# A change to a kernel

A Trainium2 kernel in Tile. Each change is traced through the code before it is run; then its result is given, and at the end why.

## The inputs

From the reference program:

~~~python
D_MODEL = 1024
BATCH = 1
SEQ = 256
DEPTH = 1
GRID_W = 64
CTX_LEN = 256
ATT_HEADS = 8
ATT_KV_HEADS = 2
ATT_GROUP = ATT_HEADS // ATT_KV_HEADS
ATT_HEAD_DIM = 64
ATT_WIDTH = ATT_HEADS * ATT_HEAD_DIM
ATT_KV_WIDTH = ATT_KV_HEADS * ATT_HEAD_DIM
WINDOW = 128
BLOCK = 128
ROPE_BASE = 10000.0
HG_WIDTH = D_MODEL // 2
HG_EXPAND = 128
HG_HEADS = HG_WIDTH // HG_EXPAND
CHUNK = 64
D_FF = 2816
N_MOD = 9
IN_WIDTH = ATT_WIDTH + 2 * ATT_KV_WIDTH + 5 * HG_WIDTH + 2 * D_MODEL
EPS = 1e-6
NEG_INF = -1e30
DEPTH_2 = 2
N_AB_LAYERS = (DEPTH_2 + 1) // 2
N_C_LAYERS = DEPTH_2 // 2
RW_HEADS = 8
RW_HEAD_DIM = 64
RW_DIM = RW_HEADS * RW_HEAD_DIM
DECAY_LORA = 64
ICLR_LORA = 64
GATE_LORA = 128
RW_COLS = 3 * RW_DIM + 2 * DECAY_LORA + 2 * ICLR_LORA + GATE_LORA
RW_SPLITS = (RW_DIM, 2 * RW_DIM, 3 * RW_DIM, 3 * RW_DIM + DECAY_LORA, 3 * RW_DIM + 2 * DECAY_LORA,
             3 * RW_DIM + 2 * DECAY_LORA + ICLR_LORA, 3 * RW_DIM + 2 * DECAY_LORA + 2 * ICLR_LORA)
def setup_inputs(seed=0):
    out = dict(first_inputs(seed))
    for name, value in second_inputs(seed + 1).items():
        if name != "x":
            out[name + "_2"] = value
    return out
def setup_inputs(seed=0):
    import zlib
    import numpy as np
    out = dict(_drawn_inputs(seed))
    spreads = {}
    factors = {'norm_pre': 3.459,
     'norm_post': 3.553,
     'attn_sink': 8.0,
     'hgrn_lb_bwd': 2.862,
     'hgrn_norm': 7.136,
     'norm1_g_2': 2.855,
     'rw_w2_2': 3.354,
     'rw_ln_w_2': 3.634,
     'rw_ln_b_2': 3.663,
     'mla_g_qa_2': 6.811,
     'mla_g_kva_2': 3.649,
     'mla_g_q_2': 8.0,
     'mla_g_k_2': 8.0,
     'gqa_g_q_2': 6.496,
     'gqa_g_k_2': 8.0}
    for name, (base, spread) in spreads.items():
        noise = np.random.default_rng([zlib.crc32(name.encode()), seed]).standard_normal(out[name].shape)
        drawn = base * np.exp(spread * noise) if base else spread * noise
        out[name] = jnp.asarray(drawn.astype(out[name].dtype))
    for name, factor in factors.items():
        out[name] = (out[name] * factor).astype(out[name].dtype)
    return out
~~~

## The kernel

This version passes the check below. Parts that the changes do not touch are left out, as marked.

~~~python
import contextlib
import itertools
import math
import numpy as np
import concourse.bass as bass
import concourse.tile as tile
from concourse import mybir
F32 = mybir.dt.float32
BF16 = mybir.dt.bfloat16
F32R = mybir.dt.float32r
I32 = mybir.dt.int32
U32 = mybir.dt.uint32
AF = mybir.ActivationFunctionType
OP = mybir.AluOpType
AX = mybir.AxisListType
PSUM = bass.MemoryType.PSUM
D = 1024
T = 256
FF = 2816
EPS = 1e-6
RW = 1920
NE = 16
LDEC = -math.exp(-0.5)
WBUFS = {"raw": 4, "hi": 2}
_MIX = ("ui", "li", "ls", "win0", "win1")
def _consts():
    i = np.arange(128)
    s, t = i[:, None], i[None, :]
    same = (s // 64) == (t // 64)
# ... lines 30 to 45 left out
    m["iota"] = np.broadcast_to(t, (128, 128))
    names = [n for n in m if n not in _MIX]
    mix = np.stack([np.asarray(m[n], np.float32) for n in _MIX])
    tri = np.stack([np.asarray(m[n], np.float32) for n in names])
# ... lines 50 to 78 left out
    small = np.concatenate([16.0 - e, np.tile([4.0, 3.0, 2.0, 1.0], 1), np.zeros(12)]).astype(np.float32)
    small = np.broadcast_to(small, (128, 32)).copy()
    return names, {"k_tri": tri, "k_mix": mix, "k_lv": np.ascontiguousarray(lv, np.float32),
                   "k_hl": np.ascontiguousarray(hl, np.float32), "k_cs": cs, "k_small": small}
def _rep(ap, n, offset, cols):
    return bass.AP(tensor=ap.tensor, offset=ap.offset + offset, ap=[[0, n], [1, cols]])
class _HT:
    def __init__(self, net, nk, ntok, name, t=None):
        self.per = 1024 // ntok
        self.tiles = [[(t or net.t)(min(self.per, nk - k), ntok, dt=F32R, name=f"{name}_{z}") for k in range(0, nk, self.per)]
                      for z in "hl"]
    def part(self, z, k, c0, n):
        return self.tiles[z][k // self.per][:, k % self.per, c0:c0 + n]
    def pair(self, k, c0, n):
        return self.part(0, k, c0, n), self.part(1, k, c0, n)
    def both(self, k, nk, c0, n):
        a = k % self.per
        return [self.tiles[z][k // self.per][:, a:a + nk, c0:c0 + n] for z in (0, 1)]
class _Cat:
    def __init__(self, *parts):
        self.k = [(h, k) for h, nk in zip(parts[::2], parts[1::2]) for k in range(nk)]
    def pair(self, k, c0, n):
        h, k = self.k[k]
        return h.pair(k, c0, n)
class _Net:
    def __init__(self, tc, io, dbg=None):
        self.tc, self.nc, self.io, self.dbg = tc, tc.nc, io, dbg or {}
        self.slots = None
        self.fill = self.wx = None
        self.wn = {"raw": 0, "hi": 0}
    def pool(self, name, bufs=1, **kw):
        return self.tc.tile_pool(name=name, bufs=bufs, **kw)
    @contextlib.contextmanager
    def phase(self, name, **counts):
        with self.pool(name, reuse_waits="tile") as p:
            own = {k: (p, n) for k, n in dict(dict(q=4, b=8, f=8), **counts).items()}
            before, self.slots = self.slots, dict(dict(s=(self.small, 32), h=(self.small, 6)), **own)
            yield self.slots
            self.slots = before
    def within(self, slots, steps):
        while True:
            before, self.slots = self.slots, slots
            done = next(steps, self) is self
            self.slots = before
            if done:
                return
            yield
    def t(self, *shape, dt=F32, name="t"):
        n = int(np.prod(shape))
        for size, key in ((32, "s"), (128, "h"), (256, "q"), (520, "b"), (1024, "f")):
            if n <= size:
                p, bufs = self.slots[key]
                return p.tile([128, *shape], dt, name=name, tag="sl_" + key, bufs=bufs)
        raise ValueError(shape)
    def ht(self, nk, ntok, name, t=None):
        return _HT(self, nk, ntok, name, t)
    def rows(self, name):
        return [self.t(1024, name=f"{name}{i}") for i in range(2)]
    def acc(self, name="acc"):
        return self.ps.tile([128, 512], F32, name=name, tag="acc", bufs=4)
    def sm(self, name="sm"):
        return self.ps.tile([128, 512], F32, name=name, tag="sm", bufs=4)
    def dram(self, shape, dt, name):
        return self.tc.dram_tile(shape, dt, name=name)
    def dma(self, out, in_):
        return self.nc.sync.dma_start(out=out, in_=in_)
    def mm(self, out, lhsT, rhs, start=True, stop=True):
        self.nc.tensor.matmul(out, lhsT=lhsT, rhs=rhs, start=start, stop=stop)
    def mm3(self, out, l, r, start, stop):
        mm = self.nc.tensor.matmul
        mm(out, lhsT=l[0], rhs=r[0], start=start, stop=False)
        mm(out, lhsT=l[0], rhs=r[1], start=False, stop=False)
        mm(out, lhsT=l[1], rhs=r[0], start=False, stop=stop)
    def tr(self, out, in_):
        self.nc.tensor.transpose(out, in_, self.ident[:in_.shape[0], :in_.shape[0]])
    def act(self, out, in_, f=AF.Copy, **kw):
        self.nc.scalar.activation(out, in_, f, **kw)
    def cp(self, out, in_):
        self.nc.vector.tensor_copy(out=out, in_=in_)
    def tt(self, out, a, b, op, e=None):
        (e or self.nc.vector).tensor_tensor(out=out, in0=a, in1=b, op=op)
    def ts(self, out, a, s1, s2, op0, op1=None, e=None):
        kw = dict(op1=op1) if op1 is not None else {}
        (e or self.nc.vector).tensor_scalar(out=out, in0=a, scalar1=s1, scalar2=s2, op0=op0, **kw)
    def stt(self, out, a, s, b, op0, op1, **kw):
        self.nc.vector.scalar_tensor_tensor(out=out, in0=a, scalar=s, in1=b, op0=op0, op1=op1, **kw)
    def red(self, out, in_, op=OP.add):
        self.nc.vector.tensor_reduce(out=out, in_=in_, axis=AX.X, op=op)
    def split(self, parts, src, e=None):
        self.act(parts[0], src)
        self.tt(parts[1], src, parts[0], OP.subtract, e)
    def rsqrt(self, ss, n, eps):
        m = ss.shape[1]
        t, r = self.t(m, name="rs_t"), self.t(m, name="rs_r")
        self.ts(t, ss, 1.0 / n, eps, OP.mult, OP.add)
        self.tt(r, t, self.mhalf[:, :m], OP.pow, e=self.nc.gpsimd)
        return r
    def row_rms(self, x, n, eps=EPS):
        ss = self.t(1, name="rms_ss")
        self.act(self.junk[:, :n], x, AF.Square, accum_out=ss)
        return self.rsqrt(ss, n, eps)
    def diag(self, r):
        dg = self.t(128, name="diag")
        self.ts(dg, self.ident, r, None, OP.mult)
        return dg
    def w_pool(self, n, extra):
        self.wn[n] += 1
        base = WBUFS[n]
        if self.wx is None or self.wn[n] % (base + extra) < base:
            return self.wp, base
        return self.wx, extra
    def w_raw(self, a, b):
        p, n = self.w_pool("raw", 3)
        return p.tile([128, a, b], F32, name="w_raw", tag="w_raw", bufs=n)
    def w_split(self, raw, e=None):
        p, n = self.w_pool("hi", 1)
        parts = [p.tile([128, *raw.shape[1:]], F32R, name=f"w_{z}", tag=f"w_{z}", bufs=n) for z in ("hi", "lo")]
        self.split(parts, raw, e)
        return parts
    def w(self, ap, a, b, e=None):
        raw = self.w_raw(a, b)
        self.dma(raw, ap.rearrange("(k p) f -> p k f", p=128))
        return self.w_split(raw, e)
    def w_by(self, w, e):
        return lambda k0, kn, c0, n: self.w(w[k0 * 128:(k0 + kn) * 128, c0:c0 + n], kn, n, e)
    def w_cat(self, wg, wu):
        def load(k0, kn, c0, n):
            raw = self.w_raw(kn, 512)
            for i, w in enumerate((wg, wu)):
                self.dma(raw[:, :, i * 256:(i + 1) * 256], w[k0 * 128:(k0 + kn) * 128, :].rearrange("(k p) f -> p k f", p=128))
            return self.w_split(raw)
        return load
    def dump(self, name, ap):
        if name in self.dbg:
            self.dma(self.dbg[name], ap)
    def setup(self, es):
# ... lines 215 to 217 left out
        self.wp = es.enter_context(self.pool("wp"))
        self.small = es.enter_context(self.pool("small", reuse_waits="tile"))
        names, _ = _consts()
        tri = c.tile([128, len(names), 128], F32, name="tri")
# ... lines 222 to 224 left out
        self.ident_r = c.tile([128, 128], F32R, name="ident_r")
        self.cp(self.ident_r, self.ident)
        self.ksm = c.tile([128, 32], F32, name="ksm")
        self.dma(self.ksm, io["k_small"])
        self.mhalf = c.tile([128, 16], F32, name="mhalf")
        nc.gpsimd.memset(self.mhalf, -0.5)
        self.id64 = c.tile([128, 64], F32, name="id64")
        self.cp(self.id64[0:64], self.ident[0:64, 0:64])
        self.cp(self.id64[64:128], self.ident[64:128, 64:128])
        self.junk = c.tile([128, 1024], BF16, name="junk")
        self.rw = [c.tile([128, 8, 16], F32R, name=f"rw{z}") for z in "hl"]
        self.us_b, self.ones_b = [c.tile([128, 128], BF16, name=f"{n}_b") for n in ("us", "ones")]
        self.cp(self.us_b, self.k["us"])
        self.cp(self.ones_b, self.k["ones"])
        self.tokr = c.tile([128, 4, 2], BF16, name="tokr")
        self.vT = c.tile([128, 128], F32, name="vT")
        with self.phase("setup"):
            rw = self.t(8, 16, name="ro_w")
            self.dma(rw, io["router_w_2"].rearrange("(k p) e -> p k e", p=128))
            self.split(self.rw, rw)
            tk = self.t(4, 2, name="tk")
            nc.gpsimd.iota(tk[:, :, 0:1], pattern=[[128, 4], [0, 1]], base=0, channel_multiplier=0, allow_small_or_imprecise_dtypes=True)
            nc.gpsimd.iota(tk[:, :, 1:2], pattern=[[0, 4], [0, 1]], base=0, channel_multiplier=1, allow_small_or_imprecise_dtypes=True)
            self.cp(self.tokr, tk)
            vr = self.t(128, name="vr")
# ... lines 250 to 252 left out
            for n in ("c", "c_ctx", "c_2", "c_ctx_2", "norm_pre", "norm1_g_2", "norm2_g_2"):
                ap = io[n]
                cnt = int(np.prod(ap.tensor.shape)) // 128
                self.dma(vr[r:r + cnt, :], bass.AP(tensor=ap.tensor, offset=ap.offset, ap=[[128, cnt], [1, 128]]))
                self.vcol[n] = r
# ... lines 258 to 265 left out
    def modulating(self):
        with self.pool("adp", side="right") as self.adp:
            self.biasr = self.adp.tile([128, 512], F32, name="biasr")
            self.nc.gpsimd.memset(self.biasr, 0.0)
            self.aT = [self.adp.tile([128, 8, 32], F32, name=f"aT{i}") for i in range(2)]
            for i, a in enumerate(self.aT):
                self.nc.vector.memset(a, 0.0)
                self.cp(a[:, :, 0:2], self.vT[:, i * 16:i * 16 + 16].rearrange("p (v k) -> p k v", v=2))
            yield
    def ada(self, pool, which, w, bias, boff, ncols, tag, groups):
        rows = self.dram([2, ncols], F32, f"ada_{tag}")
        for g in range((ncols + 2047) // 2048):
# ... lines 278 to 292 left out
            m = self.adp.tile([128, 512], F32, name="ada_m", bufs=1)
# ... lines 294 to 299 left out
            t = pool.tile([128, 4, 4, 2], F32, name=f"mt_{tag}{g}")
# ... lines 301 to 303 left out
            self.cp(t, pt.rearrange("p (b c r) -> p b c r", b=4, c=4)[:, :, :, 0:2])
            groups.append((rows, t))
            yield
    def tick(self, n=1):
        for _ in range(n):
            if self.fill is not None and next(self.fill, self) is self:
                self.fill = None
    def drain(self):
        while self.fill is not None:
            self.tick()
    def pre(self, groups, jshift, jscale, v, gcol):
        def mod_T(j):
            g, s = divmod(2 * j, 4)
            return groups[g][1][:, :, s:s + 2, v].rearrange("p b c -> p c b")
        gs, sh = self.t(8, name="pre_gs"), self.t(8, name="pre_sh")
        self.cp(sh.rearrange("p (c b) -> p c b", c=2), mod_T(jshift))
        self.stt(gs.rearrange("p (c b) -> p c b", c=2), mod_T(jscale), 1.0,
                 self.vT[:, gcol:gcol + 8].rearrange("p (c b) -> p c b", c=2), OP.add, OP.mult)
        return gs, sh
    def gate(self, groups, j, v, post=None, scale=1.0, out=None):
        if out is None:
            out = self.t(1024, name="gate")
        rows = groups[0][0]
        self.dma(out, _rep(rows, 128, v * rows.shape[1] + j * 1024, 1024))
        if post is not None:
            gp = self.t(1024, name="gate_post")
            self.dma(gp, _rep(post[0], 128, post[1], 1024))
            self.stt(out, out, scale, gp, OP.mult, OP.mult)
        return out
    def norm_T(self, groups, name="h"):
        tiles, cols = [], []
        for xs, gs, sh in groups:
            c0 = len(tiles) * 128
            for x in xs:
                tiles.append((x, self.diag(self.row_rms(x, D))))
            cols.append((c0, len(tiles) * 128, gs, sh))
        n = len(tiles) * 128
        ht = self.ht(8, n, name)
        for kk in range(8):
            ps = self.sm()
            for i, (x, dg) in enumerate(tiles):
                self.mm(ps[:, i * 128:(i + 1) * 128], x[:, kk * 128:(kk + 1) * 128], dg)
            h = self.t(n, name="nt_h")
            hi, lo = ht.pair(kk, 0, n)
            for c0, c1, gs, sh in cols:
                if kk % 2:
                    self.act(h[:, c0:c1], ps[:, c0:c1], AF.Identity, scale=gs[:, kk:kk + 1], bias=sh[:, kk:kk + 1])
                else:
                    self.ts(h[:, c0:c1], ps[:, c0:c1], gs[:, kk:kk + 1], sh[:, kk:kk + 1], OP.mult, OP.add)
            if kk % 2:
                self.cp(hi, h)
                self.tt(lo, h, hi, OP.subtract)
            else:
                self.act(hi, h)
                self.tt(lo, h, hi, OP.subtract, self.nc.gpsimd)
        return ht
    def normed_to(self, x, G, y=None, base=None):
        got = {}
        def use(i, c, n, src):
            if c == 0:
                got[i] = y[i] if y else self.t(1024, name="no_y"), self.t(2, name="no_ss")
            yg, ss = got[i]
            self.act(self.junk[:, :n], src, AF.Square, accum_out=ss[:, c // 512:c // 512 + 1])
            self.tt(yg[:, c:c + n], src, G[i][:, c:c + n], OP.mult, self.nc.gpsimd if y else None)
            if c + n == D:
                u, r = self.t(1, name="no_u"), self.t(1, name="no_r")
                self.ts(u, ss[:, 0:1], D * EPS, ss[:, 1:2], OP.add, OP.add)
                self.tt(r, u, self.mhalf[:, :1], OP.pow, self.nc.gpsimd)
                self.stt(x[i], yg, r, (base or x)[i], OP.mult, OP.add)
        return use
    def gated_to(self, x, G):
        def use(i, c, n, ps):
            t = self.t(512, name="gt_t")
            self.tt(t[:, :n], ps[:, :n], G[:, c:c + n], OP.mult)
            self.tt(x[i][:, c:c + n], x[i][:, c:c + n], t[:, :n], OP.add)
        return use
    def transpose_split(self, rows, nk, name):
        ht = self.ht(nk, 256, name)
        for k2 in range(0, nk, 2):
            ps = self.sm()
            for a in range(2):
                for i in range(2):
                    self.tr(ps[:, (a * 2 + i) * 128:(a * 2 + i + 1) * 128], rows(i, k2 + a))
            self.split(ht.both(k2, 2, 0, 256), ps.rearrange("p (a t) -> p a t", a=2))
        return ht
    def proj(self, ht, toks, w, K, chunks, use, kofs=0):
        kt = K // 128
        toks = [t if isinstance(t, tuple) else (ht, t) for t in toks]
        for grp in chunks:
            ps = {}
            step = max(1, min(kt, 1024 // max(n for _, n in grp)))
            def part(k0, kn, c0, n, i, wt):
                src, tcol = toks[i]
                if k0 == 0:
                    ps[i, c0] = self.acc()
                for k in range(kn):
                    self.mm3(ps[i, c0][:, :n], src.pair(kofs + k0 + k, tcol, 128),
                             (wt[0][:, k, :], wt[1][:, k, :]), k0 + k == 0, k0 + k == kt - 1)
            for k0 in range(0, kt, step):
                kn = min(step, kt - k0)
                last = k0 + kn == kt and len(grp) == 2
                wts = []
                for c0, n in grp:
                    wts.append(w(k0, kn, c0, n) if callable(w) else self.w(w[k0 * 128:(k0 + kn) * 128, c0:c0 + n], kn, n))
                    if not last:
                        for i in range(len(toks)):
                            part(k0, kn, c0, n, i, wts[-1])
                for i in range(len(toks) if last else 0):
                    for (c0, n), wt in zip(grp, wts):
                        part(k0, kn, c0, n, i, wt)
                    for c0, n in grp:
                        use(i, c0, n, ps[i, c0])
            if len(grp) != 2:
                for c0, n in grp:
                    for i in range(len(toks)):
                        use(i, c0, n, ps[i, c0])
    def to_rows(self, y):
        def use(i, c, n, ps):
            self.cp(y[i][:, c:c + n], ps[:, :n])
        return use
    def ffn512(self, ht, w_in, w_out, y, end):
        gsz = 4
        for g0 in range(0, 22, gsz):
            fs = list(range(g0, min(22, g0 + gsz)))
            if g0 + gsz >= 22:
                use = end()
            a_t = self.ht(len(fs), 512, "f_a")
            for f0 in fs[::2]:
                pg = {}
# ... lines 433 to 476 left out
    def ffn256(self, ht, w_in, w_out, y, end):
        for g0 in range(0, 22, 4):
            fs = range(g0, min(22, g0 + 4), 2)
            if g0 == 20:
                use = end()
            ats = []
            for f in fs:
                pg = []
                for u in range(2):
                    pg.append(self.acc())
                    for a in range(2):
                        c = u * FF + (f + a) * 128
                        wt = self.w(w_in[:, c:c + 128], 8, 128, self.nc.gpsimd if a else None)
                        for k in range(8):
                            self.mm3(pg[u][:, a * 256:(a + 1) * 256], (wt[0][:, k, :], wt[1][:, k, :]), ht.pair(k, 0, 256), k == 0, k == 7)
                        yield
                s, m = self.t(512, name="f_s"), self.t(512, name="f_m")
                self.act(s, pg[0], AF.Silu)
                self.tt(m, s, pg[1], OP.mult)
                at = self.ht(2, 256, "f_a")
                self.split(at.both(0, 2, 0, 256), m.rearrange("p (f t) -> p f t", f=2))
                ats.append(at)
            if g0 == 20:
                wts = [self.w(w_out[g0 * 128:g0 * 128 + 256, dh * 512:(dh + 1) * 512], 2, 512) for dh in range(2)]
                for t in range(2):
                    for dh, wt in enumerate(wts):
                        po = self.acc()
                        for k in range(2):
                            self.mm3(po, ats[0].pair(k, t * 128, 128), (wt[0][:, k, :], wt[1][:, k, :]), k == 0, k == 1)
                        d = y[t][:, dh * 512:(dh + 1) * 512]
                        self.tt(d, d, po, OP.add)
                        use(t, dh * 512, 512, d)
                return
            for dh in range(2):
                po = [self.acc() for _ in range(2)]
                for j, f in enumerate(fs):
                    wt = self.w(w_out[f * 128:f * 128 + 256, dh * 512:(dh + 1) * 512], 2, 512)
                    for k in range(2):
                        for t in range(2):
                            self.mm3(po[t], ats[j].pair(k, t * 128, 128), (wt[0][:, k, :], wt[1][:, k, :]),
                                     j + k == 0, j == len(fs) - 1 and k == 1)
                    yield
                for t in range(2):
                    d = y[t][:, dh * 512:(dh + 1) * 512]
                    if g0 == 0:
                        self.act(d, po[t])
                    else:
                        self.tt(d, d, po[t], OP.add)
# ... lines 525 to 561 left out
    def rope(self, out, x, cs, nh, hd, view=None):
        q = hd // 4
        a, b = self.t(nh, hd, name="ro_a"), self.t(nh, hd, name="ro_b")
        self.tt(a, x, cs[:, None, 0:hd].to_broadcast([128, nh, hd]), OP.mult)
        xv = x.rearrange("p h (g s q) -> p h g s q", g=2, s=2)
        bv = b.rearrange("p h (g s q) -> p h g s q", g=2, s=2)
        sv = cs[:, None, hd:2 * hd].rearrange("p o (g s q) -> p o g s q", g=2, s=2)
        for s in range(2):
            self.tt(bv[:, :, :, s, :], xv[:, :, :, 1 - s, :], sv[:, :, :, s, :].to_broadcast([128, nh, 2, q]), OP.mult)
        view = view or (lambda z: z)
        self.tt(out, view(a), view(b), OP.add)
    def head_norm(self, x, nh, hd, gain):
        t = self.t(nh, hd, name="hn_t")
        self.act(t, x, AF.Square)
        ss = self.t(nh, name="hn_ss")
        self.red(ss, t)
        r = self.rsqrt(ss, hd, EPS)
        self.tt(x, x, r[:, :, None].to_broadcast([128, nh, hd]), OP.mult)
        self.tt(x, x, gain[:, None, :].to_broadcast([128, nh, hd]), OP.mult)
# ... lines 581 to 603 left out
    def mixer1(self, ht, end):
# ... lines 605 to 613 left out
        sq, hg, q, gs = [], [], [], {}
# ... lines 615 to 635 left out
        def gsig(i, c):
            return gs[i, c]
# ... lines 638 to 645 left out
        S = self.t(8, 128, name="hS")
# ... lines 647 to 666 left out
        def to_T(dst, rows, c0):
            for h2 in range(2):
                ps = self.sm()
                for h in range(2):
                    for i in range(2):
                        c = c0 + (2 * h2 + h) * 128
                        self.tr(ps[:, (h * 2 + i) * 128:(h * 2 + i + 1) * 128], rows[i][:, c:c + 128])
                self.act(dst[:, 2 * h2:2 * h2 + 2, :], ps.rearrange("p (h t) -> p h t", h=2))
# ... lines 675 to 703 left out
                    def half(z, u):
                        return z.rearrange("p h (n g) -> p (h n) g", g=2 * h)[:, :, u * h:(u + 1) * h]
# ... lines 706 to 764 left out
        def mask(qt):
            return (128, self.k["win0"]) if qt == 0 else (0, self.k["win1"])
# ... lines 767 to 772 left out
        def use_a(i, c, n, ps):
            self.tt(mrg[i][:, c:c + n], ps[:, :n], gsig(i, c), OP.mult)
        def use_r(i, c, n, ps):
            t = self.t(512, name="mg_t")
            self.tt(t, ps[:, :n], gsig(i, 1024 + c), OP.mult)
            self.tt(mrg[i][:, c:c + n], mrg[i][:, c:c + n], t, OP.add)
# ... lines 779 to 784 left out
    def row(self, name, off, n):
        t = self.t(n, name="row")
        self.dma(t, _rep(self.io[name], 128, off, n))
        return t
    def ab_params(self, pool):
# ... lines 790 to 802 left out
        self.lv = pool.tile([128, 24, 64], BF16, name="lv")
        self.nc.gpsimd.dma_start(out=self.lv, in_=self.io["k_lv"])
        self.pc = pool.tile([128, 96], F32, name="pc")
# ... lines 806 to 814 left out
        self.rkb = pool.tile([128, 4, 128], F32, name="rkb")
        for c in range(4):
            self.ts(self.rkb[:, c, :], self.k["bo"], self.col("rw_r_k_2", c), None, OP.mult)
    def col(self, n, j):
        c = self.pcn[n] + j
        return self.pc[:, c:c + 1]
    def proj_T(self, ht, w, kt, blocks, use):
        for j in range(0, len(blocks), 2):
            pair = blocks[j:j + 2]
            ps = self.acc()
            for a, (c0, n) in enumerate(pair):
                wt = self.w(w[:, c0:c0 + n], kt, n, self.nc.gpsimd if a else None)
                for k in range(kt):
                    self.mm3(ps[:n, a * 256:(a + 1) * 256], (wt[0][:, k, :], wt[1][:, k, :]), ht.pair(k, 0, 256), k == 0, k == kt - 1)
            use(pair, ps.rearrange("p (a t) -> p a t", a=2))
    def head_sums(self, x):
        ps = self.sm()
        for i in range(2):
            for c in range(2):
                o = i * 4 + 2 * c
                self.mm(ps[:, o:o + 2], x[:, c, i * 128:(i + 1) * 128], self.k["bo"][:, 0:128:64])
        return ps[:, :8]
    def head_spread(self, r):
        rb = self.t(8, 64, name="hs_r")
        self.cp(rb, r[:, :, None].to_broadcast([128, 8, 64]))
        ps = self.sm()
        for c in range(2):
            for i in range(2):
                h = i * 4 + 2 * c
                o = c * 256 + i * 128
                self.mm(ps[:, o:o + 128], rb[:, h:h + 2, :].rearrange("p h d -> p (h d)"), self.ident)
        return ps.rearrange("p (a t) -> p a t", a=2)
    def mixer_ab(self, ht, keep, is_x, result):
        nc, io = self.nc, self.io
        w_in = io["ab_w_in_2"][0]
        pool = nc.gpsimd
        col = self.col
        def mixed(blocks, dst):
            def use(pair, ps):
                n = len(pair)
                pp, s = self.t(2, 258, name="ab_pp"), self.t(2, 256, name="ab_s")
                pool.memset(pp[:, :, 0:258:257], 0.0)
                self.act(pp[:, :n, 1:257], ps[:, :n, :])
                self.tt(s[:, :n], pp[:, :n, 0:256], pp[:, :n, 2:258], OP.add, e=pool)
                for a, (c0, _) in enumerate(pair):
                    b = c0 // 128
                    o = dst(b)
                    self.act(o, ps[:, a, :], scale=col(("rw_mu_2", -1.0), b))
                    self.stt(o, s[:, a], col(("rw_mu_2", 0.5), b), o, OP.mult, OP.add)
            self.proj_T(ht, w_in, 8, [(128 * b, 128) for b in blocks], use)
        LO = [self.t(256, name="ab_lo") for _ in range(3)]
        mixed((12, 13, 14), lambda b: LO[b - 12])
        self.tick()
        w2, a2, g2 = [self.t(512, name="ab_lw") for _ in range(3)]
        self.dma(w2, io["rw_w2_2"][0].rearrange("d r f -> (d r) f"))
        self.dma(a2, io["rw_a2_2"][0].rearrange("d r f -> (d r) f"))
        self.dma(g2, io["rw_g2_2"][0])
        self.act(LO[0], LO[0], AF.Tanh)
        self.act(LO[2], LO[2], AF.Sigmoid)
        sg = {}
        for d in range(2):
            r = slice(64 * d, 64 * d + 64)
            b0 = self.row("rw_w0_2", d * 512, 512)
            for i in range(2):
                pz = self.acc()
                self.mm(pz, LO[0][r, i * 128:(i + 1) * 128], w2[r, :])
                sg[d, i] = self.t(512, name="ab_sg")
                self.tt(sg[d, i], pz, b0, OP.add)
                self.act(sg[d, i], sg[d, i], AF.Sigmoid)
        om = self.ht(4, 256, "ab_om")
        orw = [self.ht(2, 256, "ab_orw") for _ in range(2)]
        r0, r1 = [self.rwkv(hf, mixed, LO, sg, a2, g2, keep, is_x, orw[hf]) for hf in range(2)]
        la = self.mla(ht, keep, is_x, om)
        for g in (r0, la, r1, r0):
            next(g)
        for n, r in ((5, r0), (9, r1)):
            for j, _ in enumerate(r):
                self.tick(2)
                if j % 2 == 0 and n:
                    n -= 1
                    next(la, None)
                    self.tick(1)
        for _ in la:
            self.tick(1)
        w_out = io["ab_w_out_2"][0]
        self.proj(_Cat(om, 4, orw[0], 2, orw[1], 2), (0, 128), lambda k0, kn, c0, n: self.w(
            w_out[(k0 + 4) % 8 * 128:((k0 + 4) % 8 + kn) * 128, c0:c0 + n], kn, n), D, [[(0, 512)], [(512, 512)]], self.gated_to(*result()))
    def rwkv(self, hf, mixed, LO, sg, a2, g2, keep, is_x, orw):
        nc, lv, col = self.nc, self.lv, self.col
        pool = nc.gpsimd
        K, R, V = [self.t(2, 256, name=f"ab_{n}") for n in "KRV"]
# ... lines 906 to 926 left out
        def ch(z):
            return z.rearrange("p c (k t) -> p c k t", k=4)
# ... lines 929 to 961 left out
        def v8(z):
            return z.rearrange("p (x t) -> p x t", x=8)
        def mk(d, l, kept):
            return lv[:, 12 * kept + 6 * d + l, None, :].to_broadcast([128, 8, 64])
        GG = {}
# ... lines 967 to 1000 left out
        Y = self.t(2, 256, name="ab_Y")
        seen = set()
        heads = [(2 * c + p, slice(64 * p, 64 * p + 64), c) for c in range(2) for p in range(2)]
        def v2(z):
            return z[:, :128].rearrange("p (c t) -> p c t", c=2)
        for step in range(4):
            for d in range(2):
# ... lines 1008 to 1010 left out
                SC = self.t(4, 128, name="ab_SC")
# ... lines 1012 to 1019 left out
                UV = self.t(4, 64, name="ab_UV")
# ... lines 1021 to 1026 left out
                if not last:
                    ST = self.t(4, 64, name="ab_ST")
# ... lines 1029 to 1032 left out
                Z = keep.get(("Z", d, hf))
# ... lines 1034 to 1047 left out
                if not last:
# ... lines 1049 to 1051 left out
                    Zn = self.zp.tile([128, 2, 64], F32, name=f"ab_Z{d}{hf}", bufs=2)
# ... lines 1053 to 1097 left out
    def mla(self, ht, keep, is_x, om):
# ... lines 1099 to 1140 left out
        vv = [self.t(8, 64, name="mla_v") if is_x else self.zp.tile([128, 8, 64], F32, name=f"mla_v{i}") for i in range(2)]
        def use_q(i, c, n, ps):
            self.act(qs[i].rearrange("p h d -> p (h d)")[:, c:c + n], ps[:, :n], scale=rr[:, i, 0:1])
        def use_kv(i, c, n, ps):
            pv_ = ps.rearrange("p (h d) -> p h d", h=4)
            h0 = c // 128
            self.act(ks[i][:, h0:h0 + 4, 0:64], pv_[:, :, 0:64], scale=rr[:, i, 1:2])
            self.ts(vv[i][:, h0:h0 + 4, :], pv_[:, :, 64:128], rr[:, i, 1:2], None, OP.mult)
# ... lines 1149 to 1164 left out
        kTn = [self.t(4, 256, name="mla_kT") if is_x else self.zp.tile([128, 4, 256], F32, name=f"mla_kT{z}") for z in range(2)]
# ... lines 1166 to 1188 left out
        def k_of(h):
            if nk == 256:
                return kTn[h // 4][0:96, h % 4, :]
            if h not in keys:
                t = keys[h] = self.t(512, name="mla_kk")
                for z in range(2):
                    nc.gpsimd.tensor_copy(out=t[0:96, z * 256:(z + 1) * 256], in_=keep["kT"][z][h // 4][0:96, h % 4, :])
            return keys[h][0:96, :]
        yield from self.attend(4, lambda h, qt: qT[h // 4][0:96, h % 4, qt * 128:(qt + 1) * 128], k_of,
                    lambda h, kt: keep["v"][kt][:, h, :], nk, 96 ** -0.5, om, 0)
    def gqa(self, ht, hc, x, G):
        nc, io = self.nc, self.io
        w = io["gqa_w_in_2"][0]
# ... lines 1202 to 1207 left out
        def use(i, c, n, ps):
            pv = ps.rearrange("p (h d) -> p h d", h=8)
            if c < 1024:
                self.cp(q[i][c // 512], pv)
            else:
                self.cp(k[i], pv[:, 0:4])
                self.act(v[i], pv[:, 4:8])
# ... lines 1215 to 1223 left out
        both = [(ht, 0), (ht, 128), (hc, 0), (hc, 128)]
        def norm(xs, nh):
            ss = self.t(len(xs) * nh, name="gq_ss")
            for j, x in enumerate(xs):
                sq = self.t(nh, 64, name="gq_sq")
                self.act(sq, x, AF.Square)
                self.red(ss[:, j * nh:(j + 1) * nh], sq)
            r = self.rsqrt(ss, 64, EPS)
            for j, x in enumerate(xs):
                self.tt(x, x, r[:, j * nh:(j + 1) * nh, None].to_broadcast([128, nh, 64]), OP.mult)
# ... lines 1234 to 1269 left out
        def rows(h):
            b = 64 * ((h // 4) % 2)
            return slice(b, b + 64)
# ... lines 1273 to 1276 left out
    def route(self, ht, n, then):
# ... lines 1278 to 1288 left out
        sc, b, key = [self.t(n, 16, name="ro_s") for _ in range(3)]
        gs, sg, mx = self.t(n, 4, name="ro_gs"), self.t(n, 4, name="ro_sg"), self.t(n, name="ro_mx")
# ... lines 1291 to 1297 left out
        self.red(gs.rearrange("p t g -> p (t g)"), pr, OP.max)
        def first(oh, vals, m, order):
            kv = key[:, :, :m]
            self.red(mx, vals, OP.max)
            self.tt(kv, vals, mx[:, :, None].to_broadcast([128, n, m]), OP.is_equal)
            self.tt(kv, kv, order[:, None, :].to_broadcast([128, n, m]), OP.mult)
            self.red(mx, kv, OP.max)
            self.tt(oh, kv, mx[:, :, None].to_broadcast([128, n, m]), OP.is_equal)
# ... lines 1306 to 1323 left out
        return ohs, ws
    def gated(self, ht, toks, wg, wu, wd, use, t=None, late=False, e=None):
        t = t or self.t
        got = {}
        def use1(i, c, n, ps):
            got[i] = ps
# ... lines 1330 to 1348 left out
    def moe(self, l, xs, groups, gates, cap, full=None):
# ... lines 1350 to 1354 left out
        ht = self.norm_T(groups, "mo_ht")
# ... lines 1356 to 1390 left out
        slot = [self.t(n, dt=I32, name="mo_slot") for _ in range(2)]
# ... lines 1392 to 1419 left out
        def find_slots():
            if full is not None:
                pf = self.sm()
                for j in range(n):
                    self.mm(pf[:, :16], self.ones_b, mk[:, j, :], j == 0, j == n - 1)
                self.red(full, pf[:, :16], OP.max)
            for j in range(2):
                self.tt(ohs[j], ohs[j], rk, OP.mult)
                self.red(sf, ohs[j])
                self.cp(slot[j], sf)
        G = []
        def use_shared(i, c, w_, p):
            if not G:
                G.extend(gates(tail))
            self.gated_to(xs, G[i])(i, c, w_, p)
        shared = self.gated(ht, [i * 128 for i in range(n)], io["shared_w_gate_2"][l], io["shared_w_up_2"][l],
                            io["shared_w_down_2"][l], use_shared, late=True)
        def own(*shape, dt=F32, name="t"):
            return self.wx.tile([128, *shape], dt, name=name, bufs=4 if pick and name[:4] == "mo_e" else 2)
        t = own if nb == 1 else self.t
        ets = {}
        def tail(name, bufs):
            if self.tails is None:
                return self.t(1024, name="mo_" + name)
            return self.tails.tile([128, 1024], F32, name="mo_" + name, bufs=bufs)
        def expert(e):
            if not pick:
                ets[e] = self.ht(8, cap, "mo_e", t)
            elif e % 2 == 0:
# ... lines 1449 to 1471 left out
            def use(i, c, n_, p):
                (self.act if c else self.cp)(yr[i][:, c:c + n_], p[:, :n_])
            cols = [e % 2 * 128] if pick else [b * 128 for b in range(nb)]
            yield from self.gated(et, cols, io["moe_w_gate_2"][l, e], io["moe_w_up_2"][l, e],
                                  io["moe_w_down_2"][l, e], use, t, e=nc.gpsimd if e < NE - 2 else None)
            for b in range(nb):
# ... lines 1478 to 1487 left out
        else:
            live = [shared]
            for e in range(NE + 2):
# ... lines 1491 to 1497 left out
                for g in live[::-1]:
                    if next(g, self) is self:
                        live.remove(g)
        for _ in shared:
            pass
        for i in range(n):
            t = tail("t", 2)
            for j in range(2):
                yg = own(1024, name="mo_hg") if self.tails and i < 2 and j == 0 else tail("yg", 2)
                nc.gpsimd.indirect_dma_start(out=yg, out_offset=None, in_=yd,
                                             in_offset=bass.IndirectOffsetOnAxis(ap=slot[j][:, i:i + 1], axis=0))
# ... lines 1509 to 1512 left out
            self.tt(t, t, G[i], OP.mult)
            self.tt(xs[i], xs[i], t, OP.add)
    def run(self, out):
        nc, io = self.nc, self.io
        with contextlib.ExitStack() as es:
# ... lines 1518 to 1520 left out
            def load(n, p, name):
                ts_ = [p.tile([128, 1024], F32, name=f"{name}{i}") for i in range(2)]
                for i in range(2):
                    self.dma(ts_[i], io[n][0, i * 128:(i + 1) * 128, :])
                return ts_
# ... lines 1526 to 1528 left out
            def ada2(l, mods):
                return self.ada(mods, 1, io["ada_w_2"][l], io["ada_b_2"], l * 6 * D, 6 * D, f"b{l}", m2[l])
            with self.pool("mods1", side="right") as mods1, self.pool("rc", side="right") as rc:
                m1 = []
                ada1 = self.ada(mods1, 0, io["w_ada"][0], io["b_ada"], 0, 9 * D, "a", m1)
                n0 = self.vcol["norm_pre"]
                def pre1(j, v):
                    return self.pre(m1, 3 * j, 3 * j + 1, v, n0 + 8 * j)
                def gate1(j, v, sc):
                    return self.gate(m1, 3 * j + 2, v, (io["norm_post"], j * D), sc * math.sqrt(D))
                xc = load("ctx", rc, "xc")
                with self.modulating(), self.phase("p1", f=23, b=8):
                    while not m1:
                        next(ada1)
                    self.fill = itertools.chain(ada1, ada2(0, mods2))
                    ht = self.norm_T([(x,) + pre1(0, 0), (xc,) + pre1(0, 1)])
                    y = self.rows("y") + self.rows("yc")
                    def end():
                        G = [gate1(0, v, 0.5) for v in range(2)]
                        return self.normed_to(x + xc, [G[0], G[0], G[1], G[1]], y)
                    self.ffn512(ht, io["ffn1_w_in"][0], io["ffn1_w_out"][0], y, end)
                    self.drain()
                for i in range(2):
                    self.dump(f"x1{i}", x[i])
                    self.dump(f"c1{i}", xc[i])
                with self.phase("p2", f=16, b=22):
                    ht = self.norm_T([(x,) + pre1(1, 0), (xc,) + pre1(1, 1)])
                    for i in range(2):
                        self.dma(xc[i], io["ctx_2"][0, i * 128:(i + 1) * 128, :])
                    self.mixer1(ht, lambda: self.normed_to(x, [gate1(1, 0, 1.0)] * 2))
                    for i in range(2):
                        self.dump(f"x2{i}", x[i])
                n1, n2 = self.vcol["norm1_g_2"], self.vcol["norm2_g_2"]
                def pre2(l, j, v):
                    return self.pre(m2[l], 3 * j, 3 * j + 1, v, (n1, n2)[j] + 8 * l)
                def gate2(l, j, v, out=None):
                    return self.gate(m2[l], 3 * j + 2, v, out=out)
                keep = {}
                zp = contextlib.ExitStack()
                self.zp = zp.enter_context(self.pool("zp"))
                with self.phase("abp", b=0, f=0, q=0):
                    self.ab_params(self.zp)
                for i in range(2):
                    self.dma(save[i], x[i])
                with self.phase("p3", s=8, h=2, q=2, f=4, b=6) as p3:
                    def end():
                        G = [gate1(2, 0, 0.5)] * 2
                        base = [self.t(1024, name="x_was") for _ in range(2)]
                        for i in range(2):
                            self.dma(base[i], save[i])
                        return self.normed_to(x, G, x, base)
                    def feed():
                        ht = self.norm_T([(x,) + pre1(2, 0)])
                        yield
                        yield from self.ffn256(ht, io["ffn2_w_in"][0], io["ffn2_w_out"][0], x, end)
                    self.fill = self.within(p3, feed())
                    with self.phase("ab1", f=8, b=20, q=8):
                        self.mixer_ab(self.norm_T([(xc,) + pre2(0, 0, 1)]), keep, False, lambda: (xc, gate2(0, 0, 1)))
                        for i in range(2):
                            self.dump(f"l00{i}", xc[i])
                            self.dma(save[2 + i], xc[i])
                    self.drain()
                    for i in range(2):
                        self.dump(f"x3{i}", x[i])
            with self.modulating(), self.phase("ab0", f=13, b=23, q=9):
                self.fill = ada2(1, mods2)
                self.mixer_ab(self.norm_T([(x,) + pre2(0, 0, 0)]), keep, True, lambda: (x, gate2(0, 0, 0)))
                self.drain()
                for i in range(2):
                    self.dump(f"l01{i}", x[i])
                    self.dma(save[i], x[i])
            zp.close()
            xc = [rp.tile([128, 1024], F32, name=f"c{i}") for i in range(2)]
            for i in range(2):
                self.dma(xc[i], save[2 + i])
            full = rp.tile([128, 2], F32, name="full")
            self.rest(pre2, gate2, x, xc, out, (128, 128), full)
            with self.phase("flag"):
                m, mi = self.t(1, name="fl_m"), self.t(1, dt=I32, name="fl_i")
                self.red(m, full, OP.max)
                self.cp(mi, m)
                fullest = nc.values_load(mi[0:1, 0:1], min_val=0, max_val=4 * 128)
                with self.tc.If(fullest > 128):
                    for i, t in enumerate(x + xc):
                        self.dma(t, save[i])
                    self.rest(pre2, gate2, x, xc, out, (512, 256))
    def rest(self, pre2, gate2, x, xc, out, caps, full=None):
        u = "" if full is not None else "z"
        first = full is not None
        with (self.pool("tails", reuse_waits="tile", side="right") if first else contextlib.nullcontext()) as self.tails, \
                self.phase("mo0" + u, **(dict(f=10, b=7, q=3) if first else dict(f=24, b=6, q=3))), \
                (self.pool("wx0", reuse_waits="tile") if first else contextlib.nullcontext()) as self.wx:
            def gates(l, vs, tail):
                for v in vs:
                    g = gate2(l, 1, v, tail("G", len(vs)))
                    yield g
                    yield g
            self.moe(0, x + xc, [(x,) + pre2(0, 1, 0), (xc,) + pre2(0, 1, 1)], lambda tail: gates(0, (0, 1), tail), caps[0],
                     full[:, 0:1] if full is not None else None)
            for i in range(2):
                self.dump(f"m0x{i}", x[i])
                self.dump(f"m0c{i}", xc[i])
        self.wx = self.tails = None
        with self.phase("gq" + u, f=17, b=14, q=16):
            with self.tc.high_priority(offset=100):
                ht = self.norm_T([(x,) + pre2(1, 0, 0)])
            self.gqa(ht, self.norm_T([(xc,) + pre2(1, 0, 1)]), x, gate2(1, 0, 0))
            for i in range(2):
                self.dump(f"l1{i}", x[i])
        with self.phase("mo1" + u, **(dict(f=9, b=10) if first else dict(f=18, b=6))), \
                (self.pool("wx1", reuse_waits="tile") if first else contextlib.nullcontext()) as self.wx:
            self.moe(1, x, [(x,) + pre2(1, 1, 0)], lambda tail: gates(1, (0,), tail), caps[1], full[:, 1:2] if full is not None else None)
        self.wx = None
        for i in range(2):
            self.dma(out[0, i * 128:(i + 1) * 128, :], x[i])
_INS = ["x", "c", "ctx", "c_ctx", "w_ada", "b_ada", "norm_pre", "norm_post", "ffn1_w_in", "ffn1_w_out",
        "ffn2_w_in", "ffn2_w_out", "mix_w_in", "attn_sink", "hgrn_lb_fwd", "hgrn_lb_bwd", "hgrn_norm",
        "w_o_attn", "w_o_hgrn", "w_out", "c_2", "ctx_2", "c_ctx_2", "ada_w_2", "ada_b_2", "norm1_g_2",
        "norm2_g_2", "ab_w_in_2", "ab_w_out_2", "rw_mu_2", "rw_w0_2", "rw_w2_2", "rw_a0_2", "rw_a2_2",
        "rw_k_k_2", "rw_k_a_2", "rw_r_k_2", "rw_g2_2", "rw_ln_w_2", "rw_ln_b_2", "mla_g_qa_2",
        "mla_w_q_up_2", "mla_g_kva_2", "mla_w_kv_up_2", "mla_g_q_2", "mla_g_k_2", "gqa_w_in_2",
        "gqa_w_out_2", "gqa_g_q_2", "gqa_g_k_2", "router_w_2", "router_b_2", "moe_w_gate_2", "moe_w_up_2",
        "moe_w_down_2", "shared_w_gate_2", "shared_w_up_2", "shared_w_down_2"]
def kernel(**inputs):
    import concourse.bacc as bacc
    from concourse.bass_utils import run_bass_kernel_spmd
    nc = bacc.Bacc("TRN2", target_bir_lowering=False, num_devices=1)
    arrays, io = {}, {}
    data = {n: np.ascontiguousarray(inputs[n]) for n in _INS}
    data.update(_consts()[1])
    for name, a in data.items():
        arrays[f"in_{name}"] = a
        io[name] = nc.dram_tensor(f"in_{name}", a.shape, mybir.dt.from_np(a.dtype), kind="ExternalInput").ap()
    out = nc.dram_tensor("out_0", (1, T, D), F32, kind="ExternalOutput").ap()
    with tile.TileContext(nc, schedule_with_timeline_sim=True) as tc:
        _Net(tc, io).run(out)
    r = run_bass_kernel_spmd(nc, [arrays], core_ids=[0])
    return r.results[0]["out_0"]
~~~

## The check

Each version is built for the chip and then run in the instruction-level simulator with its race detector on. The run must end, and the outputs must be finite and agree with the reference within bounds. A version can fail by a data race, a semaphore race, a deadlock, NaN or inf, wrong values, a read of memory that it has not written, or a refusal by the build. The simulator fills memory that was never written with NaN and refuses most reads of bytes that still belong to an earlier tile. Tile gives a tile its slot at its first write; tiles of one tag take their slots in the order in which the code first writes them, while other ready work may be reordered; a deadlock over slots is found when the kernel is built.

## Change 1, to the kernel above

~~~diff
--- before.py
+++ after.py
@@ -111,8 +111,9 @@
     @contextlib.contextmanager
     def phase(self, name, **counts):
         with self.pool(name, reuse_waits="tile") as p:
-            own = {k: (p, n) for k, n in dict(dict(q=4, b=8, f=8), **counts).items()}
-            before, self.slots = self.slots, dict(dict(s=(self.small, 32), h=(self.small, 6)), **own)
+            own = {k: (p, n, "sl_" + k) for k, n in dict(dict(q=4, b=8, f=8), **counts).items()}
+            small = dict(s=(self.small, 24, "sl_s"), h=(self.small, 3, "sl_h"), n_s=(self.small, 12, "sl_ns"), n_h=(self.small, 4, "sl_nh"))
+            before, self.slots = self.slots, dict(small, **own)
             yield self.slots
             self.slots = before
     def within(self, slots, steps):
@@ -127,8 +128,8 @@
         n = int(np.prod(shape))
         for size, key in ((32, "s"), (128, "h"), (256, "q"), (520, "b"), (1024, "f")):
             if n <= size:
-                p, bufs = self.slots[key]
-                return p.tile([128, *shape], dt, name=name, tag="sl_" + key, bufs=bufs)
+                p, bufs, tag = self.slots[key]
+                return p.tile([128, *shape], dt, name=name, tag=tag, bufs=bufs)
         raise ValueError(shape)
     def ht(self, nk, ntok, name, t=None):
         return _HT(self, nk, ntok, name, t)
@@ -332,11 +333,15 @@
         return out
     def norm_T(self, groups, name="h"):
         tiles, cols = [], []
-        for xs, gs, sh in groups:
+        before = self.slots
+        if "s" not in before or before["s"][0] is self.small:
+            self.slots = dict(before, s=before["n_s"], h=before["n_h"])
+        for xs, mod in groups:
             c0 = len(tiles) * 128
             for x in xs:
                 tiles.append((x, self.diag(self.row_rms(x, D))))
-            cols.append((c0, len(tiles) * 128, gs, sh))
+            cols.append((c0, len(tiles) * 128, *mod()))
+        self.slots = before
         n = len(tiles) * 128
         ht = self.ht(8, n, name)
         for kk in range(8):
@@ -1541,7 +1546,7 @@
                     while not m1:
                         next(ada1)
                     self.fill = itertools.chain(ada1, ada2(0, mods2))
-                    ht = self.norm_T([(x,) + pre1(0, 0), (xc,) + pre1(0, 1)])
+                    ht = self.norm_T([(x, lambda: pre1(0, 0)), (xc, lambda: pre1(0, 1))])
                     y = self.rows("y") + self.rows("yc")
                     def end():
                         G = [gate1(0, v, 0.5) for v in range(2)]
@@ -1552,7 +1557,7 @@
                     self.dump(f"x1{i}", x[i])
                     self.dump(f"c1{i}", xc[i])
                 with self.phase("p2", f=16, b=22):
-                    ht = self.norm_T([(x,) + pre1(1, 0), (xc,) + pre1(1, 1)])
+                    ht = self.norm_T([(x, lambda: pre1(1, 0)), (xc, lambda: pre1(1, 1))])
                     for i in range(2):
                         self.dma(xc[i], io["ctx_2"][0, i * 128:(i + 1) * 128, :])
                     self.mixer1(ht, lambda: self.normed_to(x, [gate1(1, 0, 1.0)] * 2))
@@ -1578,12 +1583,12 @@
                             self.dma(base[i], save[i])
                         return self.normed_to(x, G, x, base)
                     def feed():
-                        ht = self.norm_T([(x,) + pre1(2, 0)])
+                        ht = self.norm_T([(x, lambda: pre1(2, 0))])
                         yield
                         yield from self.ffn256(ht, io["ffn2_w_in"][0], io["ffn2_w_out"][0], x, end)
                     self.fill = self.within(p3, feed())
                     with self.phase("ab1", f=8, b=20, q=8):
-                        self.mixer_ab(self.norm_T([(xc,) + pre2(0, 0, 1)]), keep, False, lambda: (xc, gate2(0, 0, 1)))
+                        self.mixer_ab(self.norm_T([(xc, lambda: pre2(0, 0, 1))]), keep, False, lambda: (xc, gate2(0, 0, 1)))
                         for i in range(2):
                             self.dump(f"l00{i}", xc[i])
                             self.dma(save[2 + i], xc[i])
@@ -1592,7 +1597,7 @@
                         self.dump(f"x3{i}", x[i])
             with self.modulating(), self.phase("ab0", f=13, b=23, q=9):
                 self.fill = ada2(1, mods2)
-                self.mixer_ab(self.norm_T([(x,) + pre2(0, 0, 0)]), keep, True, lambda: (x, gate2(0, 0, 0)))
+                self.mixer_ab(self.norm_T([(x, lambda: pre2(0, 0, 0))]), keep, True, lambda: (x, gate2(0, 0, 0)))
                 self.drain()
                 for i in range(2):
                     self.dump(f"l01{i}", x[i])
@@ -1623,7 +1628,7 @@
                     g = gate2(l, 1, v, tail("G", len(vs)))
                     yield g
                     yield g
-            self.moe(0, x + xc, [(x,) + pre2(0, 1, 0), (xc,) + pre2(0, 1, 1)], lambda tail: gates(0, (0, 1), tail), caps[0],
+            self.moe(0, x + xc, [(x, lambda: pre2(0, 1, 0)), (xc, lambda: pre2(0, 1, 1))], lambda tail: gates(0, (0, 1), tail), caps[0],
                      full[:, 0:1] if full is not None else None)
             for i in range(2):
                 self.dump(f"m0x{i}", x[i])
@@ -1631,13 +1636,13 @@
         self.wx = self.tails = None
         with self.phase("gq" + u, f=17, b=14, q=16):
             with self.tc.high_priority(offset=100):
-                ht = self.norm_T([(x,) + pre2(1, 0, 0)])
-            self.gqa(ht, self.norm_T([(xc,) + pre2(1, 0, 1)]), x, gate2(1, 0, 0))
+                ht = self.norm_T([(x, lambda: pre2(1, 0, 0))])
+            self.gqa(ht, self.norm_T([(xc, lambda: pre2(1, 0, 1))]), x, gate2(1, 0, 0))
             for i in range(2):
                 self.dump(f"l1{i}", x[i])
         with self.phase("mo1" + u, **(dict(f=9, b=10) if first else dict(f=18, b=6))), \
                 (self.pool("wx1", reuse_waits="tile") if first else contextlib.nullcontext()) as self.wx:
-            self.moe(1, x, [(x,) + pre2(1, 1, 0)], lambda tail: gates(1, (0,), tail), caps[1], full[:, 1:2] if full is not None else None)
+            self.moe(1, x, [(x, lambda: pre2(1, 1, 0))], lambda tail: gates(1, (0,), tail), caps[1], full[:, 1:2] if full is not None else None)
         self.wx = None
         for i in range(2):
             self.dma(out[0, i * 128:(i + 1) * 128, :], x[i])
~~~

### Trace

1. The hunks, in order.
 - `phase`: each slot entry becomes (pool, bufs, tag). In `self.small`, `sl_s` goes from 32 to 24 and `sl_h` from 6 to 3. New tags are `sl_ns` (12) and `sl_nh` (4).
 - `t`: unpacks three fields and uses the stored tag.
 - `norm_T`: swaps `s` and `h` to the new entries for the statistics, diagonals and modulation columns, calls `mod()` after the row statistics, then restores the slots.
 - Calls in p1, p2, feed, ab1, ab0, mo0, gq and mo1: an eager `pre` tuple becomes a lambda.
 - No PSUM tag, hand-written semaphore or index changes.

2. Does every slot entry have three fields? `own` is built as `(p, n, "sl_" + k)` and all four `small` entries carry a tag. `within` passes the p3 dictionary through whole. The printed unpacking in `t` matches, so this closes.

3. Does p3 keep its own small slots? Its counts give `s=8, h=2` from pool `p`, and `dict(small, **own)` lets these win. In `norm_T`, `before["s"][0] is self.small` is false, so no swap happens. Two rows need two `diag` tiles in h=2. The s requests are 3 + 3 + 2 = 8 for 8 slots. There is no yield between swap and restore, so a fill step cannot see borrowed slots.

4. Is 12 enough for `sl_ns` with four rows?
 - Row 0 takes `rms_ss`, `rs_t`, `rs_r` (1 to 3), and row 1 takes 4 to 6.
 - `mod()` takes `pre_gs`, `pre_sh` (7, 8).
 - Rows 2 and 3 take 9 to 14, and the last `mod()` takes 15 and 16.
 - Request 13 needs a slot back. `rms_ss` of row 0 is last read by the `ts` in `rsqrt`, which needs nothing later. Only 7 and 8 stay held until the kk loop.
 
 No cycle arises.

5. Is 4 enough for `sl_nh`? `diag` is called once per row, so there are at most 4, all read in every kk trip. The first trip reads `tiles[0..3]`, trip 4 does the same, and trip 7 ends them. The next `norm_T` (gq calls it twice, two rows each) waits for matmuls that need none of its own tiles. The `nt_h` tile is made after the restore, with 256 or 512 elements, so it goes to `q` or `b`. This closes too.

6. Does the late `mod()` read the right thing? Each lambda names literal indices and is called inside the same `norm_T` call, with no loop variable captured late. In p1, `while not m1` has already supplied group 0; `pre1(0, v)` needs `divmod(0, 4)` and `divmod(2, 4)`, both group 0. `gs` and `sh` are written by `cp` and `stt` before the kk loop reads them. The same columns are read as before.

7. Does space grow? `sl_h` plus `sl_nh` is 7 against 6, one more tile of 128 fp32, 512 bytes. `sl_ns` holds tiles of at most 8 fp32 while `sl_s` loses 8 slots. Any growth is small and the full total cannot be formed from the printed lines.

8. Is 3 enough for the remaining `sl_h` users? The setup phase makes `ro_w` with 8 × 16 = 128 elements and `vr` with 128, so at least two at once. This fits.

9. What does routing take in layer 0? `self.moe(0, x + xc, ...)` passes 2 + 2 = 4 row tiles, so n = 4. In `route`: `sc, b, key = [self.t(n, 16, name="ro_s") for _ in range(3)]`. Each has 4 × 16 = 64 elements, which is over 32 and at most 128, so key `h`. The mo0 phase gives only `f`, `b`, `q`, so `h` is `(self.small, 3, "sl_h")`; the swap of `norm_T` has been restored by then. These three tiles fill the tag once written.

10. Must another 64-element tile be written while they live? `first(oh, vals, m, order)` uses `kv = key[:, :, :m]`, then ends in `self.tt(oh, kv, mx..., OP.is_equal)`. `find_slots` runs `self.tt(ohs[j], ohs[j], rk, OP.mult)` for j = 0 and 1, so two one-hot masks over the 16 experts survive `route`. The lines that create `ohs` and call `first` are left out. If they come from `self.t`, as the neighbouring tiles do, each is again an `h` tile: 4 × 16 × 4 bytes = 256 bytes.

11. Run by hand for n = 4.
 - Slots 0, 1, 2 hold `sc`, `b`, `key`.
 - The first pick writes `kv` in `key`, then writes `ohs[0]`, the fourth tile, with no slot left.
 - `key` cannot be released: this very write reads it, and the second pick writes and reads it again.
 - The second pick needs candidate values with the first pick excluded, so it needs `ohs[0]` first; the values tile stays held. Weights `ws` need scores under the masks, which holds the scores tile.
 
 The write of `ohs[0]` waits for a slot whose last accessor comes after that write. That is a cycle. With 6 slots, `sc`, `b`, `key`, `ohs[0]`, `ohs[1]` make 5 and fit.

12. Does reordering or the other layer help? Reordering cannot move an accessor of `key` that depends on `ohs[0]` in front of it. For layer 1, n = 2 gives 2 × 16 = 32 elements, which is key `s` with 24 slots, so that call is fine. Layer 0 is built in any case. After routing, `ohs[0]`, `ohs[1]`, `rk` and the mask `mk` read by the `pf` matmuls would also be up to four such tiles against 3, a second tight place.

13. Forecast. The new tags, the late modulation and the p3 exception hold. The fault met first should be the shrink of `sl_h` to 3 while four-row routing already fills three with `sc`, `b`, `key` and needs its masks besides. It would be a slot deadlock found at the build, on every schedule. The remaining doubt is the unprinted allocation of `ohs`.

Verdict before the run: it deadlocks (chance of passing: 12 in 100).

### Result

The version deadlocked.

~~~text
DeadlockException: Deadlock detected!
Tile ro_oh_15825 (needed by I-15831, InstTensorTensor from kernel.py::160) is waiting for a slot of tag 'sl_h' of pool 'small' (bufs=3); all of that tag's slots are held by ro_s_15805, ro_s_15806, ro_s_15807.
Tile w_raw_16391 (needed by I-16392, InstDMACopy from kernel.py::145) is waiting for a slot of tag 'w_raw' (without tag= or offset=, a tile's tag is its name) of pool 'wx0' (bufs=3); all of that tag's slots are held by w_raw_16264, w_raw_16277, w_raw_16290.
Tile w_hi_16253 (needed by I-16255, InstActivation from kernel.py::156) is waiting for a slot of tag 'w_hi' (without tag= or offset=, a tile's tag is its name) of pool 'wx0' (bufs=1); all of that tag's slots are held by w_hi_16155.
Tile ga_m_16071 (needed by I-16073, InstTensorTensor from kernel.py::160) is waiting for a slot of tag 'sl_q' of pool 'mo0' (bufs=3); all of that tag's slots are held by ga_m_16063, ga_m_16067, ga_s_16070.
Tile w_hi_16181 (needed by I-16183, InstActivation from kernel.py::156) is waiting for a slot of tag 'w_hi' (without tag= or offset=, a tile's tag is its name) of pool 'wp' (bufs=2); all of that tag's slots are held by w_hi_16141, w_hi_16168.
Tile w_raw_16364 (needed by I-16365, InstDMACopy from kernel.py::145) is waiting for a slot of tag 'w_raw' (without tag= or offset=, a tile's tag is its name) of pool 'wp' (bufs=4); all of that tag's slots are held by w_raw_16178, w_raw_16250, w_raw_16314, w_raw_16320.
If the tiles on a line above must be live at the same time, raise bufs= for their tag or give some of them another tag.
  line 1668, in kernel: with tile.TileContext(nc, schedule_with_timeline_sim=True) as tc:
~~~

## Trying a fix

Step 11 found it: `ro_oh_15825` is its `ohs[0]`, and the three `ro_s` holders of `sl_h` (bufs=3) are `sc`, `b`, `key`. The cut to 3 set it off. Pooling the 3 and 4 slots as one tag of 7 supplies five without adding bytes.

~~~diff
--- before.py
+++ after.py
@@ -113,5 +113,5 @@
         with self.pool(name, reuse_waits="tile") as p:
             own = {k: (p, n, "sl_" + k) for k, n in dict(dict(q=4, b=8, f=8), **counts).items()}
-            small = dict(s=(self.small, 24, "sl_s"), h=(self.small, 3, "sl_h"), n_s=(self.small, 12, "sl_ns"), n_h=(self.small, 4, "sl_nh"))
+            small = dict(s=(self.small, 24, "sl_s"), h=(self.small, 7, "sl_h"), n_s=(self.small, 12, "sl_ns"), n_h=(self.small, 7, "sl_h"))
             before, self.slots = self.slots, dict(small, **own)
             yield self.slots
~~~

Seven slots hold the five routing tiles, and the kernel before the change passed with six that diagonals shared too. The byte total stays at 3 + 4 tiles; the late modulation and `sl_ns` stay. Diagonals again queue with other `sl_h` tiles, in nearly the old order. The main risk is `sl_s` at 24 in phases gq and mo1, which the first deadlock may have hidden; that seems small. Chance of passing: 88 in 100.

The patched version passed the check.

The pass confirms that seven slots are enough for routing and for the diagonals, in every phase that the check builds; it was not run on a chip. The patch cures the fault for the check. It gives up the separate tag for diagonals, which can again wait behind other `sl_h` tiles. The "five routing tiles" rest on left-out lines.

## Why change 1 failed

The rule comes from the message: tiles of one tag that must live together need that many slots, and a tile cannot be written while every holder is still used by that write or by work that must wait for it. Before the change, six shared slots protected four-row routing: the diagonals were done with theirs after the last kk trip, so routing could take them.

On a chip. The build stops while the instructions are being ordered, so no program exists and nothing reaches a chip.

The trace in hindsight. The forecast was right. Steps 9 to 11 decided it. Step 4 has one slip, "Only 7 and 8 stay held until the kk loop": requests 15 and 16, the second `pre_gs` and `pre_sh`, are held too, making four of 12. Its finding stands. Steps 10 and 11 rested on left-out lines for the allocation of `ohs` and the later use of `sc` and `b`; the result confirms the mask's tag and all three holders. The second tight place in step 12 (`ohs`, `rk`, `mk` against 3) is a guess that no run tested; the patched version gives that tag seven slots.

To carry over. When a shared tag's slot count is cut because one user moved to its own tag, recount the remaining users at every shape they are built with, since a size-keyed allocator can send the same tile to another tag when n grows from 2 to 4.
